# A change to a kernel

A Trainium2 kernel in Tile. Each change is traced through the code before it is run; then its result is given, and at the end why.

## The inputs

From the reference program:

~~~python
D_MODEL = 1024
BATCH = 1
SEQ = 256
DEPTH = 4
GRID_W = 64
CTX_LEN = 256
N_MIXERS = 3
N_A = (DEPTH + 2) // 3
N_B = (DEPTH + 1) // 3
N_C = DEPTH // 3
ALPHA = (2.0 * DEPTH) ** 0.25
BETA_INIT = (8.0 * DEPTH) ** -0.25
D_FF = 4 * D_MODEL
EPS = 1e-6
LN_EPS = 1e-5
H_A = 8
DK_A = D_MODEL // H_A
DV_A = D_MODEL // H_A
KEY_A = H_A * DK_A
VAL_A = H_A * DV_A
CONV_CH_A = 2 * KEY_A + VAL_A
IN_A = CONV_CH_A + VAL_A + 4 * H_A
CONV_K = 5
CHUNK_A = 64
H_B = 8
DH_B = D_MODEL // (2 * H_B)
DV_B = 2 * DH_B
QK_B = 2 * H_B * DH_B
IN_B = 2 * QK_B + H_B * DV_B
Q_BLOCK = 128
ROPE_BASE = 10000.0
H_C = 4
DQK_C = D_MODEL // (2 * H_C)
DV_C = D_MODEL // H_C
QK_C = H_C * DQK_C
VAL_C = H_C * DV_C
IN_C = 2 * QK_C + 2 * VAL_C + 4 * H_C
CHUNK_C = 64
kernel_name = 'hybrid_gdn_diffattn_mlstm_deepnorm_dit'
~~~

The reference program's inputs, by name, type and shape:

~~~text
x: float32 [1, 256, 1024]
c: float32 [1, 1024]
ctx: float32 [1, 256, 1024]
c_ctx: float32 [1024]
w_mod: float32 [4, 1024, 6144]
b_mod: float32 [4, 6144]
ln_g: float32 [4, 2, 1024]
ln_b: float32 [4, 2, 1024]
w_in_a: float32 [2, 1024, 4128]
conv_a: float32 [2, 5, 3072]
a_log_a: float32 [2, 2, 8]
dt_bias_a: float32 [2, 2, 8]
norm_a: float32 [2, 128]
w_out_a: float32 [2, 1024, 1024]
w_in_b: float32 [1, 1024, 3072]
lam_b: float32 [1, 4, 64]
subln_b: float32 [1, 128]
w_out_b: float32 [1, 1024, 1024]
w_in_c: float32 [1, 1024, 3088]
gate_bias_c: float32 [1, 4, 4]
norm_c: float32 [1, 1024]
w_out_c: float32 [1, 1024, 1024]
w1: float32 [4, 1024, 4096]
w2: float32 [4, 4096, 1024]
~~~

## The kernel

This version passes the check below. Parts that the changes do not touch are left out, as marked.

~~~python
import math
from contextlib import ExitStack
import numpy as np
import concourse.bass as bass
import concourse.tile as tile
from concourse import mybir
from concourse._compat import with_exitstack
F32 = mybir.dt.float32
F32R = mybir.dt.float32r
I32 = mybir.dt.int32
AF = mybir.ActivationFunctionType
ALU = mybir.AluOpType
AX = mybir.AxisListType
P = 128
D = 1024
NT = 512
NS = 256
DEPTH = 4
ALPHA = (2.0 * DEPTH) ** 0.25
EPS = 1e-6
LN_EPS = 1e-5
LAM_INIT = 0.8 - 0.6 * math.exp(-0.3)
NEG = -1.0e30
LO, HI = slice(0, NT), slice(NT, 2 * NT)
CTX = slice(0, NS)
LAT = slice(NS, NT)
STREAM = (CTX, LAT)
# ... lines 28 to 35 stand in the diff
for _name, _w in (("b_mod", 4 * 48), ("ln_g", 64), ("ln_b", 64), ("conv", 240), ("norm_a", 2), ("a_log", 32),
                  ("dt_bias", 32), ("subln", 1), ("lam", 256), ("gate_bias", 16), ("norm_c", 8), ("c", 16)):
    OFF[_name] = _n
    _n += _w
NPAR = _n
COFF = {}
_n = 0
for _name in ("ident", "tri_f", "tri_b", "neg_f", "neg_b", "ones"):
# ... lines 44 to 46 left out
def c128(c):
    return slice(128 * c, 128 * c + 128)
def span(streams):
    return slice(0, NT) if len(streams) == 2 else STREAM[streams[0]]
class Net:
    def __init__(self, ctx, tc, ins, out, layers, dbg):
        self.tc, self.nc, self.ins, self.out, self.dbg = tc, tc.nc, ins, out, dbg
        self.layers = layers
        mk = lambda name, bufs, **k: ctx.enter_context(tc.tile_pool(name=name, bufs=bufs, **k))
        self.const = mk("const", 1)
        self.small = mk("small", 2)
        self.wp = mk("wp", 3)
# ... lines 59 to 61 left out
    def u(self, name, cols=1024):
        return self.up.tile([P, cols], F32, tag="u", name=name)
    def ps(self, name="psd", tag="d"):
        return self.psp.tile([P, NT], F32, tag=tag, name=name, bufs={"d": 3, "s": 3, "o": 2}[tag])
    def sm(self, name, n, bufs=2):
        return self.small.tile([P, n], F32, tag=name, name=name, bufs=bufs)
    def cst(self, name):
        return self.cons[:, COFF[name]:COFF[name] + 128]
    def par(self, name, i, n=1):
        return self.pars[:, OFF[name] + i:OFF[name] + i + n]
    def wblock(self, src, keep=False):
        nc = self.nc
        with self.tc.high_priority(offset=WPRI):
            raw = self.wp.tile([P, 1024], F32, tag="raw", name="raw", bufs=WRAW)
            nc.sync.dma_start(out=raw, in_=src)
            if keep:
                hi, lo = (self.u(n)[:, :].bitcast(F32R) for n in ("khi", "klo"))
            else:
                hi, lo = (self.wp.tile([P, 1024], F32R, tag=n, name=n, bufs=WHL)[:, :] for n in ("whi", "wlo"))
            nc.scalar.copy(hi, raw)
            nc.vector.tensor_tensor(out=lo, in0=raw, in1=hi.bitcast(F32), op=ALU.subtract)
        return hi, lo
    def dense(self, w, act, ps, streams=BOTH):
        nc = self.nc
        hi, lo = w
        c = span(streams)
        for k in range(8):
            rh, rl = act[k]
            s = c128(k)
            nc.tensor.matmul(ps[:, c], hi[:, s], rh[:, c], start=k == 0, stop=False)
            nc.tensor.matmul(ps[:, c], hi[:, s], rl[:, c], start=False, stop=False)
            nc.tensor.matmul(ps[:, c], lo[:, s], rh[:, c], start=False, stop=k == 7)
    def proj(self, src, act, streams=BOTH):
        ps = self.ps()
# ... lines 96 to 106 stand in the diff
        self.nc.vector.tensor_tensor(out=lo, in0=src, in1=hi.bitcast(F32), op=ALU.subtract)
    def new_act(self, nm, n=8):
        r = []
        for _ in range(n):
            t = self.u(nm)
            r.append((t[:, HI].bitcast(F32R), t[:, LO].bitcast(F32R)))
        return r
    def setup(self):
        nc = self.nc
        self.cons = self.const.tile([P, NCONST], F32, name="cons")
        self.pars = self.const.tile([P, NPAR], F32, name="pars")
        nc.scalar.dma_start(out=self.pars, in_=self.ins["params"])
        nc.scalar.dma_start(out=self.cons, in_=self.ins["consts"])
        c16 = self.par("c", 0, 16)
        th = self.sm("th", 16, 1)
        nc.scalar.activation(th, c16, AF.Tanh, scale=0.5)
        nc.vector.scalar_tensor_tensor(out=th, in0=th, scalar=1.0, in1=c16, op0=ALU.add, op1=ALU.mult)
        self.sil = self.const.tile([P, 8, 32], F32, name="sil")
# ... lines 125 to 130 stand in the diff
        for v in (LN_EPS, EPS):
            self.bias[v] = self.const.tile([P, 1], F32, name=f"bias{len(self.bias)}")
            nc.vector.memset(self.bias[v], v)
        def scaled(name, src, f):
            t = self.const.tile([P, src.shape[1]], F32, name=name)
            nc.vector.tensor_scalar(out=t, in0=src, scalar1=f, scalar2=None, op0=ALU.mult)
            return t
        self.lng = scaled("lng", self.par("ln_g", 0, 64), -0.5)
        self.lnag = scaled("lnag", self.par("ln_g", 0, 64), -0.5 * ALPHA)
        self.lnab = scaled("lnab", self.par("ln_b", 0, 64), ALPHA)
        self.convh = scaled("convh", self.par("conv", 0, 240), 0.5)
        self.normh = scaled("normh", self.par("norm_a", 0, 2), 0.5)
        self.normch = scaled("normch", self.par("norm_c", 0, 8), 0.5)
        self.gsub = scaled("gsub", self.par("subln", 0), 1.0 - LAM_INIT)
        self.mod = {}
        self.lag = []
    def later(self, n, f, *a):
        self.lag.append([n, f, a])
    def tick(self):
        now = [e for e in self.lag if e[0] <= 1]
        self.lag = [[n - 1, f, a] for n, f, a in self.lag if n > 1]
        for _, f, a in now:
            f(*a)
# ... lines 154 to 191 stand in the diff
            else:
                o = (li * 2 + lnk) * 8
                nc.vector.scalar_tensor_tensor(out=a[:, ss], in0=sc, scalar=1.0, in1=self.lng[:, o:o + 8], op0=ALU.add, op1=ALU.mult)
                nc.vector.scalar_tensor_tensor(out=b[:, ss], in0=sc, scalar=1.0, in1=self.par("ln_b", o, 8), op0=ALU.add, op1=ALU.mult)
                nc.vector.tensor_tensor(out=b[:, ss], in0=b[:, ss], in1=sh, op=ALU.add)
        return a, b
    def emit_h(self, m, b, s, aff, act):
        i = 8 * s + b
        c = STREAM[s]
        hi, lo = act[b]
        if b % 4 == 0:
            self.hf = self.u("hf")
        hf = self.hf[:, 256 * (b % 4):256 * (b % 4) + 256]
        self.nc.vector.tensor_scalar(out=hf, in0=m, scalar1=aff[0][:, i:i + 1], scalar2=aff[1][:, i:i + 1], op0=ALU.mult, op1=ALU.add)
        self.split(hf, hi[:, c], lo[:, c])
    def start_x(self, li):
        nc = self.nc
        xs = []
        for b in range(0, 8, 2):
# ... lines 211 to 222 stand in the diff
        c = span(streams)
        self.xa = []
        for b in range(0, 8, 2):
            t = self.u("xa")
            v = t.rearrange("p (b t) -> p b t", b=2)
            nc.gpsimd.dma_start(out=v[:, :, c], in_=(self.ins["x"] if first else self.spill)[:, b:b + 2, c])
            if first:
                nc.scalar.mul(v[:, :, c], v[:, :, c], ALPHA)
            self.xa += [t[:, LO], t[:, HI]]
    def residual(self, ps, li, j, b, s, acc=None):
        nc = self.nc
        c = STREAM[s]
        x = self.xa[b][:, c]
        nc.vector.scalar_tensor_tensor(out=x, in0=ps[:, c], scalar=self.mvec(li, s, j, b, 1), in1=x, op0=ALU.mult, op1=ALU.add)
        if acc is not None and b:
            nc.vector.tensor_tensor(out=acc, in0=self.xa[0][:, c] if b == 1 else acc, in1=x, op=ALU.add)
    def layer_norm(self, li, lnk, s, acc, aff, act, spill=None):
        nc = self.nc
        c = STREAM[s]
# ... lines 242 to 251 left out
        rt = self.u("rs", NT)
        r, t = rt[:, CTX], rt[:, LAT]
# ... lines 254 to 258 left out
        base = (li * 2 + lnk) * 8
        for b in range(8):
            x = xa[b][:, c]
            nc.vector.tensor_tensor(out=x, in0=x, in1=r, op=ALU.mult)
            if act is None:
                nc.vector.tensor_scalar(out=x, in0=x, scalar1=self.lng[:, base + b:base + b + 1], scalar2=self.par("ln_b", base + b),
                                        op0=ALU.mult, op1=ALU.add)
                nc.sync.dma_start(out=self.out[:, b], in_=x)
            else:
                self.emit_h(x, b, s, aff, act)
# ... lines 269 to 272 left out
    def out_norm(self, srcs, operand, li, gate, lnk, streams, aff, act, spill=None):
        kept = {}
        for s in streams:
            acc = self.u("acc", NS)
            for b in range(8):
                if b in kept:
                    w = kept[b]
                else:
                    w = self.wblock(srcs[b], keep=len(streams) == 2 and b < KEEP)
                    if len(streams) == 2 and b < KEEP:
                        kept[b] = w
                ps = self.ps()
                self.dense(w, operand, ps, (s,))
                self.residual(ps, li, gate, b, s, acc)
            self.layer_norm(li, lnk, s, acc, aff, act, spill)
    def rsqrt_small(self, x, n, name):
        nc = self.nc
        y, t, h = (self.sm(name + k, n) for k in "yth")
# ... lines 291 to 293 left out
        for _ in range(3):
# ... lines 295 to 297 left out
        return y
    def mlp(self, li, act, streams, aff, nact, spill):
        nc = self.nc
        cs = span(streams)
        for qt in range(4):
# ... lines 303 to 309 stand in the diff
                r = self.u("relu", NT)[:, cs]
                nc.scalar.activation(r, ps[:, cs], AF.Relu)
                nc.scalar.activation(r, r, AF.Square)
                self.split(r, hi[:, cs], lo[:, cs])
            if qt == 3:
                self.out_norm([self.ins["w2"][li, qt, b] for b in range(8)], u, li, 5, 1, streams, aff(), nact, spill)
                break
            for b in range(8):
                ps = self.proj(self.ins["w2"][li, qt, b], u, streams)
                for s in streams:
                    self.residual(ps, li, 5, b, s)
    def run(self):
        self.setup()
        L = self.layers
        act = self.start_x(L[0])
        for n, li in enumerate(L):
            last = n == len(L) - 1
# ... lines 327 to 335 stand in the diff
            w = self.ins[("w_out_a", "w_out_b", "w_out_c")[kind]]
# ... lines 337 to 352 stand in the diff
        nc = self.nc
        e, z, q = (self.sm(name + k, n, 1) for k in "ezq")
        nc.scalar.activation(e, x, AF.Abs)
        nc.scalar.activation(e, e, AF.Exp, scale=-1.0)
        nc.vector.tensor_scalar(out=z, in0=e, scalar1=2.0, scalar2=None, op0=ALU.add)
# ... lines 358 to 367 left out
    def gdn_gates(self, j, ps, G):
        nc = self.nc
        rows = self.u("grow", NT)
        nc.scalar.copy(rows[0:32, :], ps[0:32, :])
        tp = self.ps("gtp", "s")
        for c in range(4):
            nc.tensor.transpose(tp[:, 32 * c:32 * c + 32], rows[0:32, c128(c)], self.cst("ident")[0:32, 0:32])
        src = tp[:, 0:128].rearrange("p (c d w g h) -> p c w d g h", c=4, d=2, w=2, g=2)
        dgh = lambda t, c: t[:, 16 * c:16 * c + 16].rearrange("p (g d h) -> p d g h", g=2, d=2)
        nat = lambda n: self.par(n, 16 * j, 16).rearrange("p (d g h) -> p d g h", d=2, g=2)
        a, beta, g = self.sm("ga", 64, 1), self.sm("beta", 64, 1), self.sm("gg", 64, 1)
        yield
        for c in range(4):
            nc.vector.tensor_tensor(out=dgh(a, c), in0=src[:, c, 0], in1=nat("dt_bias"), op=ALU.add)
            nc.scalar.activation(dgh(beta, c), src[:, c, 1], AF.Tanh, scale=0.5)
        nc.vector.tensor_scalar(out=beta, in0=beta, scalar1=0.5, scalar2=0.5, op0=ALU.mult, op1=ALU.add)
        sp = self.softplus(a, 64, "gs")
        ea = self.sm("gea", 16, 1)
        nc.scalar.activation(dgh(ea, 0), nat("a_log"), AF.Exp)
        for c in range(4):
            cs = slice(16 * c, 16 * c + 16)
# ... lines 389 to 392 left out
        for d, tri in enumerate(("tri_f", "tri_b")):
            nc.tensor.matmul(dv(cp[:, 0:64], d), self.cst(tri), dv(g, d), start=True, stop=True)
        nc.tensor.matmul(cp[:, 64:128], self.cst("ones"), g, start=True, stop=True)
        gc, egl, edl, neg = (self.sm(n, 64, 1) for n in ("gc", "egl", "edl", "neg"))
# ... lines 397 to 404 left out
        nc.tensor.transpose(tp2[0:64, 0:128], gc, self.cst("ident"))
# ... lines 406 to 410 left out
    def conv_silu(self, j, blk, ps, out, streams):
        nc = self.nc
        cs, n = span(streams), len(streams)
# ... lines 414 to 419 left out
        for t in (0, 1, 3, 4):
            d = t - 2
            o = slice(max(0, -d), NS - max(0, d))
            i = slice(max(0, d), NS - max(0, -d))
# ... lines 424 to 429 left out
    def norms(self, src, chunks, dst, i, mul, add):
        nc = self.nc
        a, b = 128 * chunks[0], 128 * chunks[-1] + 128
        sq = self.u("nsq", NT)
        nc.scalar.activation(sq[:, a:b], src[:, a:b], AF.Square)
        ps = self.ps("nps", "s")
        for c in chunks:
            nc.tensor.matmul(ps[:, c:c + 1], sq[:, c128(c)], self.cst("ones")[:, 0:1], start=True, stop=True)
        nc.vector.tensor_scalar(out=dst.rearrange("p (c h) -> p c h", c=4)[:, chunks[0]:chunks[-1] + 1, i],
                                in0=ps[:, chunks[0]:chunks[-1] + 1], scalar1=mul, scalar2=add, op0=ALU.mult, op1=ALU.add)
    def gdn_inverse(self, bn):
# ... lines 441 to 444 left out
        sl = lambda n, s=32: slice(s * n, s * n + s)
        for d, b, q, lo in quad:
            for hf in range(2):
                nc.scalar.copy(cv[sl(q), 16 * lo + 8 * hf:16 * lo + 8 * hf + 8, :], bn[d][hf][sl(b), :, sl(b)])
# ... lines 449 to 458 left out
        for j in range(31):
            r, c = 31 - j, j + 1
            t3 = tmp[:, 0:r * c].rearrange("p (i c) -> p i c", i=r)
            nc.vector.tensor_tensor(out=t3, in0=G3[:, j + 1:32, j:j + 1].to_broadcast([P, r, c]),
                                    in1=W3[:, j:j + 1, 0:c].to_broadcast([P, r, c]), op=ALU.mult)
# ... lines 464 to 473 left out
        for d, b, q, lo in quad:
            pq, pb = sl(q), sl(b)
            for hf in range(2):
                nc.scalar.copy(bn[d][hf][pb, :, pb], R[d][pq, 16 * lo + 8 * hf:16 * lo + 8 * hf + 8, :])
            if b // 2 == d:
                nc.scalar.copy(T64[pb, :, 32 * (b % 2):32 * (b % 2) + 32], R[1 - d][pq, sl(lo, 16), :])
            elif b == 2 - d:
                nc.scalar.copy(T32[pb], R[1 - d][pq, sl(lo, 16), :])
# ... lines 482 to 487 left out
        qs = self.u("qs", NT)
# ... lines 489 to 502 left out
        for d, r, c in pairs:
            for hf in range(2):
                nc.scalar.copy(bn[d][hf][sl(r), :, sl(c)], x1v[sl(r), 8 * hf:8 * hf + 8])
# ... lines 506 to 508 left out
        H = (slice(0, 64), slice(64, 128))
        for hf in range(2):
            q2 = self.ps("q2", "s")
            q2v = b3(q2, 8)
            q2s = self.u("q2s", NT)
            q2sv = b3(q2s, 8)
            for i in range(8):
                for d in range(2):
                    nc.tensor.matmul(q2v[H[1 - d], i, :], bn[d][hf][H[d], i, H[1 - d]], T64[H[d], 8 * hf + i, :], start=True, stop=True)
# ... lines 518 to 526 left out
    def gdn_prep(self, g, G, st):
        nc = self.nc
        ss = st["ss"]
# ... lines 530 to 541 left out
    def gdn_chain(self, g, G, st, chunks):
# ... lines 543 to 549 left out
        for c in range(4):
            hf, m0 = c // 2, 4 * (c % 2)
# ... lines 552 to 560 left out
            for d in range(2):
                for h in range(4):
                    hh = c128(4 * d + h)
                    nc.vector.scalar_tensor_tensor(out=e[:, hh], in0=e[:, hh], scalar=col("gc", c, d, h),
                                                   in1=self.cst(("neg_f", "neg_b")[d]), op0=ALU.subtract, op1=ALU.min)
            nc.scalar.activation(e, e, AF.Exp)
            for d in range(2):
                if m0 == 0:
                    bn[d][hf] = t8("bn")
                    if c in chunks:
                        qkm[d][hf] = t8("qkm")
                for h in range(4):
                    i = (2 * c + d) * 4 + h
                    nc.vector.scalar_tensor_tensor(out=bn[d][hf][:, m0 + h, :], in0=kk[:, c128(h)], scalar=nb[:, i:i + 1],
                                                   in1=e[:, c128(4 * d + h)], op0=ALU.mult, op1=ALU.mult)
                if c in chunks:
                    nc.vector.tensor_tensor(out=qkm[d][hf][:, m0:m0 + 4, :], in0=qk.rearrange("p (h x) -> p h x", h=4),
# ... lines 578 to 580 left out
    def gc_row(self, G, c, g, d=None, out=None):
        r0, n = (8 * (2 * c + g), 8) if d is None else (8 * (2 * c + g) + 4 * d, 4)
        e = self.u("row") if out is None else out
        self.nc.gpsimd.dma_start(out=e.rearrange("p (x t) -> p x t", x=n),
                                 in_=G["drow"][r0:r0 + n, :].unsqueeze(0).to_broadcast([P, n, 128]))
# ... lines 586 to 600 left out
    def gdn_scan(self, g, j, G, st, chunks):
# ... lines 602 to 604 left out
        ms = self.sm("oms", 16)
        S, ops, seen, ob = [None, None], {}, {}, {}
        for s in range(4):
# ... lines 608 to 611 left out
            if s == 0:
                X = [[vR(h, cc[d]) for h in range(4)] for d in range(2)]
            else:
                kp = []
                for d in range(2):
# ... lines 617 to 619 left out
                    kp.append(p)
                xt = self.u("X")
                X = [[xt[:, c128(4 * d + h)] for h in range(4)] for d in range(2)]
                for d in range(2):
                    for h in range(4):
                        nc.vector.scalar_tensor_tensor(out=X[d][h], in0=kp[d][:, c128(h)], scalar=col("neg", cc[d], d, h),
                                                       in1=vR(h, cc[d]), op0=ALU.mult, op1=ALU.add)
            ys = []
            for d in range(2):
                c = cc[d]
                yp = self.ps("yp", "s")
                for h in range(4):
                    nc.tensor.matmul(yp[:, c128(h)], bn[d][c // 2][:, 4 * (c % 2) + h, :], X[d][h], start=True, stop=True)
# ... lines 633 to 641 left out
                ys.append(y)
# ... lines 643 to 682 left out
    def gdn_norm(self, sx, st, ms, o):
        nc = self.nc
        q8 = slice(8 * sx, 8 * sx + 8)
# ... lines 686 to 691 left out
    def gdn_gate(self, sx, j, st):
        nc = self.nc
        o = st["on"][sx]
        for h in range(4):
            if h % 2 == 0:
                tp = self.ps("otp", "s")
            for ci in range(2):
                nc.tensor.transpose(tp[:, c128(2 * (h % 2) + ci)], o[:, c128(4 * ci + h)], self.cst("ident"))
            z = st["z"][h][:, STREAM[sx]]
# ... lines 701 to 704 left out
            hi, lo = st["o"][h]
            self.split(z, hi[:, STREAM[sx]], lo[:, STREAM[sx]])
        yield
    def gdn(self, j, li, act, need):
        nc = self.nc
        streams = BOTH if need else (1,)
# ... lines 711 to 723 stand in the diff
            self.later(2, self.norms, t[:, LO], (0, 1, 2, 3), st["ss"], i, 1.0, EPS)
            if i == 3:
# ... lines 726 to 732 stand in the diff
        def v_job(g, i):
            st = sts[g]
            t = self.u("kv")
            st["kv"].append(t)
            ps = self.proj(src[j, 16 + 4 * g + i], act)
            v = self.conv_silu(j, 16 + 4 * g + i, ps, None, BOTH)
            self.later(2, natural, t, st, i, v)
        def natural(t, st, i, v):
            for half, m in ((0, st["kq"][i]), (1, v)):
                tp = self.ps("ktp", "s")
                for c in range(4):
                    nc.tensor.transpose(tp[:, c128(c)], m[:, c128(c)], self.cst("ident"))
# ... lines 745 to 749 left out
        def z_job(g, i):
            if i % 2 == 0:
                self.zt = self.u("z")
            t = self.zt[:, HI if i % 2 else LO]
            sts[g]["z"].append(t)
            ps = self.proj(src[j, 24 + 4 * g + i], act, streams)
            z = t[:, cs]
# ... lines 757 to 763 stand in the diff
        ns = len(streams)
        for i in range(3):
            k_job(0, i)
        self.weave([(k_job, 0, 3)] + jobs(q_job, 0), [gates], 1)
# ... lines 768 to 774 stand in the diff
        def step():
            while live:
                try:
                    next(live[0])
                    return
                except StopIteration:
                    live.pop(0)
        for w, (f, g, i) in enumerate(jobs):
            f(g, i)
            self.tick()
            for _ in range(n if w >= wait else 0):
                step()
        self.flush()
        while live:
            step()
    def v_block(self, src, act):
        nc = self.nc
        ws = [self.wblock(src[kp], keep=True) for kp in range(4)]
        for t in range(4):
            ps = self.ps()
            for k in range(8):
                hi, lo = ws[k // 2]
                w = slice(512 * (k % 2), 512 * (k % 2) + 512)
                nc.tensor.matmul(ps, act[k][0][:, c128(t)], hi[:, w], start=k == 0, stop=False)
                nc.tensor.matmul(ps, act[k][1][:, c128(t)], hi[:, w], start=False, stop=False)
                nc.tensor.matmul(ps, act[k][0][:, c128(t)], lo[:, w], start=False, stop=k == 7)
            yield t, ps
    def rope_evac(self, ps, out, rope, scale):
# ... lines 803 to 805 left out
        nc.vector.stream_shuffle(sw, ps[:, LAT], [(k + 16) % 32 for k in range(32)])
        nc.vector.scalar_tensor_tensor(out=out[:, LAT], in0=ps[:, LAT], scalar=scale, in1=rope[:, 0:NS], op0=ALU.mult, op1=ALU.mult)
        nc.vector.scalar_tensor_tensor(out=sw, in0=sw, scalar=scale, in1=rope[:, NS:2 * NS], op0=ALU.mult, op1=ALU.mult)
        nc.vector.tensor_tensor(out=out[:, LAT], in0=out[:, LAT], in1=sw, op=ALU.add)
    def att_scores(self, qk, nlam):
# ... lines 811 to 814 left out
        for qt in range(4):
            n = 256 if qt < 2 else 512
            e = ce[:, 512 * qt:512 * qt + 512] if qt < 2 else self.u("el")
            mx, z = self.sm("mx", 2, 4), self.sm("z2", 2, 4)
            for t in range(2):
                sp = self.ps("sp", "s")[:, 0:n]
                h = slice(64 * t, 64 * t + 64)
                nc.tensor.matmul(sp, q[h, c128(qt)], k[h, 0:n], start=True, stop=True)
                nc.vector.tensor_reduce(out=mx[:, t:t + 1], in_=sp, op=ALU.max, axis=AX.X, negate=True)
# ... lines 824 to 828 left out
            res.append(e[:, 0:n])
            yield res
    def att_values(self, h, res, v, o, ms):
        nc = self.nc
        aT = []
        for s in range(2):
            t = self.u("aT").rearrange("p (k q) -> p k q", q=NS)
            for q2 in range(2):
# ... lines 837 to 839 left out
                for kt in range(nk):
                    nc.tensor.transpose(tp[:, c128(kt)], e[:, c128(kt)], self.cst("ident"))
                nc.scalar.copy(t[:, 0:nk, c128(q2)], tp[:, 0:128 * nk].rearrange("p (k q) -> p k q", q=128))
                yield
            aT.append(t)
# ... lines 845 to 854 left out
    def att_finish(self, os, ms, res):
# ... lines 856 to 859 left out
        for i in range(4):
# ... lines 861 to 864 left out
            for qt in range(4):
                nc.tensor.transpose(tp[:, c128(qt)], os[i][:, c128(qt)], self.cst("ident"))
            t = self.u("ao")
            hi, lo = t[:, HI].bitcast(F32R), t[:, LO].bitcast(F32R)
            nc.scalar.mul(hi, tp, self.gsub)
            nc.vector.scalar_tensor_tensor(out=lo, in0=tp, scalar=self.gsub, in1=hi.bitcast(F32), op0=ALU.mult, op1=ALU.subtract)
            res.append((hi, lo))
            yield
    def attention(self, j, li, act, need):
        nc = self.nc
        rope = self.u("rope", NT)
        nc.gpsimd.dma_start(out=rope, in_=self.ins["rope"])
        lam = self.par("lam", 0, 256)
        lt, ls, nlam = self.sm("lamt", 64, 1), self.sm("lams", 2, 1), self.sm("nlam", 1, 1)
        for i in range(2):
            nc.vector.scalar_tensor_tensor(out=lt, in0=lam[:, 128 * i:128 * i + 64], scalar=1.0, in1=lam[:, 128 * i + 64:128 * i + 128],
                                           op0=ALU.mult, op1=ALU.mult, accum_out=ls[:, i:i + 1])
        nc.scalar.activation(ls, ls, AF.Exp)
# ... lines 883 to 893 stand in the diff
        def v_job(g):
            for t, ps in self.v_block(self.ins["w_v_b"][g], act):
                nc.scalar.copy(vals[t][:, 512 * g:512 * g + 512], ps)
                yield
        def s_job(h):
            for sc[h] in self.att_scores(qk.pop(h), nlam):
                yield
        def t_job(h):
            if h % 4 == 0:
                om[h // 4] = [], self.sm("ams", 16)
            os, ms = om[h // 4]
            if h % 2 == 0:
                self.onat = self.u("onat")
# ... lines 907 to 913 stand in the diff
        run(s_job(0))
# ... lines 915 to 924 stand in the diff
            next(s, None)
            next(t, None)
# ... lines 927 to 934 stand in the diff
            next(fin, None)
            if h == 3:
                fin = self.att_finish(*om[0], out)
        run(fin)
        run(self.att_finish(*om[1], out))
        return out
    def mlstm_gates(self, ps, G):
        nc = self.nc
        ident = self.cst("ident")
        rows = self.u("mrow", NT)
        nc.scalar.copy(rows[0:32, :], ps[0:32, :])
        tp = self.ps("mtp", "s")
        for t in range(4):
            nc.tensor.transpose(tp[:, 32 * t:32 * t + 32], rows[0:32, c128(t)], ident[0:32, 0:32])
        src = tp[:, 0:128].rearrange("p (t r) -> p t r", t=4)
        gn = self.sm("mgn", 64, 1)
        nc.vector.tensor_tensor(out=gn.rearrange("p (t r) -> p t r", t=4), in0=src[:, :, 0:16],
                                in1=self.par("gate_bias", 0, 16).unsqueeze(1).to_broadcast([P, 4, 16]), op=ALU.add)
        gv = gn.rearrange("p (t d w h) -> p t d w h", t=4, d=2, w=2)
        v3 = lambda x: x.rearrange("p (d t h) -> p d t h", d=2, t=4)
        nf, lsum, bc, R = (self.sm(n, 32, 1) for n in ("mnf", "mls", "mbc", "mR"))
# ... lines 956 to 962 left out
        for d, tri in enumerate(("tri_f", "tri_b")):
            nc.tensor.matmul(cp[:, 16 * d:16 * d + 16], self.cst(tri), lf[:, 16 * d:16 * d + 16], start=True, stop=True)
        nc.tensor.matmul(cp[:, 32:64], self.cst("ones"), lf, start=True, stop=True)
# ... lines 966 to 977 left out
        for d in range(2):
            for t in range(4):
                nc.tensor.matmul(rp[32 * d:32 * d + 4, c128(t)], v3(R)[:, d, t], ident, start=True, stop=True)
        Mt = self.u("mM")
        M, rb = Mt[:, LO], Mt[:, HI]
        for q in (slice(0, 4), slice(32, 36)):
# ... lines 984 to 986 left out
        scan(slice(0, 4), slice(0, NT), 0.0)
        scan(slice(32, 36), slice(255, None, -1), 0.0)
        scan(slice(32, 36), slice(511, 255, -1), M[32:36, 0:1])
        yield
        drow = self.dram.tile([4, 2, 512], F32, tag="mdr", name="mdr")
        em = self.sm("mem", 32, 1)
        nM = self.u("mnM", NT)
        for d in range(2):
            q = slice(32 * d, 32 * d + 4)
# ... lines 996 to 998 left out
            for t in range(4):
                nc.tensor.transpose(mp[:, 4 * t:4 * t + 4], M[q, c128(t)], ident[q, 32 * d:32 * d + 4])
# ... lines 1001 to 1003 left out
    def mlstm_weights(self, h, q, k, G):
# ... lines 1005 to 1007 left out
        nc.gpsimd.dma_start(out=nm.rearrange("p (d t) -> p d t", d=2), in_=G["drow"][h:h + 1].to_broadcast([P, 2, 512]))
# ... lines 1009 to 1012 left out
        for jt in range(4):
# ... lines 1014 to 1017 left out
            elif jt == 2:
                for i in range(2):
                    nc.tensor.matmul(kq[:, STREAM[i]], k[:, c128(2 + i)], q[:, LAT], start=True, stop=True)
            o = 0 if jt < 2 else 256 * (jt - 2) - 256
            wt = self.u("mw")
            W.append(wt)
            for d in range(2):
# ... lines 1025 to 1028 left out
                nc.vector.scalar_tensor_tensor(out=w[:, dg], in0=m[:, dg], scalar=rj, in1=self.cst(("neg_f", "neg_b")[d]),
# ... lines 1030 to 1036 left out
    def mlstm_values(self, h, W, va, G, hs, ms):
# ... lines 1038 to 1040 left out
        for it in range(4):
            for d in range(2):
# ... lines 1043 to 1047 left out
                den = self.sm("den", 1, 4)
# ... lines 1049 to 1059 left out
    def mlstm_finish(self, h, hs, ms, th, out):
# ... lines 1061 to 1067 left out
        for vb in range(2):
            tp = self.ps("htp", "s")
            for it in range(4):
                nc.tensor.transpose(tp[:, c128(it)], hv[:, it, c128(vb)], self.cst("ident"))
            x = th[:, HI if vb else LO]
            out += self.new_act("mo", 1)
            hi, lo = out[-1]
            g = self.normch[:, 2 * h + vb:2 * h + vb + 1]
            nc.vector.scalar_tensor_tensor(out=x, in0=x, scalar=1.0, in1=tp, op0=ALU.add, op1=ALU.mult)
            nc.scalar.mul(hi, x, g)
            nc.vector.scalar_tensor_tensor(out=lo, in0=x, scalar=g, in1=hi.bitcast(F32), op0=ALU.mult, op1=ALU.subtract)
            yield
    def mlstm(self, j, li, act, need):
# ... lines 1081 to 1093 stand in the diff
            else:
                nc.scalar.copy(qk[h][:, HI], ps)
        def o_job(h, vb):
            ps = self.proj(src[8 + 2 * h + vb], act)
            if vb == 0:
                th[h] = self.u("mth")
            nc.scalar.activation(th[h][:, HI if vb else LO], ps, AF.Tanh, scale=0.5)
        def w_job(h):
            for W[h] in self.mlstm_weights(h, qk[h][:, LO], qk[h][:, HI], G):
                yield
        def t_job(h):
            hs, ms = self.u("hs"), self.sm("mms", 4)
# ... lines 1106 to 1112 stand in the diff
            for t, ps in self.v_block(self.ins["w_v_c"][g], act):
# ... lines 1114 to 1120 stand in the diff
            o_job(h, 0)
            next(w, None)
            o_job(h, 1)
            next(w, None)
# ... lines 1125 to 1140 stand in the diff
@with_exitstack
def kernel_body(ctx: ExitStack, tc: tile.TileContext, ins, out, layers=(0, 1, 2, 3), dbg=None, cls=Net):
    cls(ctx, tc, ins, out, layers, dbg).run()
def _cols(a):
    return np.ascontiguousarray(a.reshape(-1, P).T)
def _rep(a):
    return np.broadcast_to(a.reshape(1, -1), (P, a.size))
def _blocks(w):
    k, m = w.shape
    a = w.reshape(k // 1024, 8, P, m // P, P)
    return np.ascontiguousarray(a.transpose(3, 0, 2, 1, 4)).reshape(m // P, k // 1024, P, 1024)
def _moving(w):
    k, m = w.shape
    a = w.reshape(4, 2, P, m // 512, 512)
    return np.ascontiguousarray(a.transpose(3, 0, 2, 1, 4)).reshape(m // 512, 4, P, 1024)
def _consts():
    c = np.zeros((P, NCONST), np.float32)
    i = np.arange(P)
    put = lambda n, a: c.__setitem__((slice(None), slice(COFF[n], COFF[n] + a.shape[1])), a)
    put("ident", np.eye(P, dtype=np.float32))
    put("tri_f", (i[:, None] <= i[None, :]).astype(np.float32))
    put("tri_b", (i[:, None] >= i[None, :]).astype(np.float32))
    put("neg_f", np.where(i[:, None] <= i[None, :], 0.0, NEG).astype(np.float32))
    put("neg_b", np.where(i[:, None] >= i[None, :], 0.0, NEG).astype(np.float32))
    put("ones", np.ones((P, P), np.float32))
    t = np.arange(NS)
    pos = np.stack([t // 64, t % 64]).astype(np.float32)
    half = 32
    inv = (np.float32(10000.0) ** (-np.arange(0, half, 2, dtype=np.float32) / np.float32(half))).astype(np.float32)
    d = i % 64
    ang = pos[d // 32] * inv[d % 16][:, None]
    sign = np.where((d % 32) < 16, -1.0, 1.0).astype(np.float32)[:, None]
    return c, np.concatenate([np.cos(ang).astype(np.float32), np.sin(ang).astype(np.float32) * sign], 1)
def prepare(x, c, ctx, c_ctx, w_mod, b_mod, ln_g, ln_b, w_in_a, conv_a, a_log_a, dt_bias_a, norm_a, w_out_a,
            w_in_b, lam_b, subln_b, w_out_b, w_in_c, gate_bias_c, norm_c, w_out_c, w1, w2):
# ... lines 1176 to 1182 stand in the diff
    put("ln_g", _cols(ln_g))
    put("ln_b", _cols(ln_b))
    put("conv", np.ascontiguousarray(conv_a.reshape(2, 5, 24, P).transpose(3, 0, 2, 1)).reshape(P, 240))
    put("norm_a", _cols(norm_a))
    put("a_log", _rep(a_log_a))
# ... lines 1188 to 1192 left out
    put("c", np.ascontiguousarray(np.stack([c_ctx, c[0]]).reshape(2, 8, P).transpose(2, 1, 0)).reshape(P, 16))
    f["params"] = p
    f["consts"], f["rope"] = _consts()
    ga = np.zeros((2, 1024, P), np.float32)
    ga[:, :, :32] = w_in_a[:, :, 4096:4128]
    f["w_in_a"] = np.stack([_blocks(np.concatenate([w_in_a[j, :, :4096], ga[j]], 1))[:, 0] for j in range(2)])
    f["w_qk_b"] = _blocks(w_in_b[0, :, :2048])[:, 0]
    f["w_v_b"] = _moving(w_in_b[0, :, 2048:])
    gc = np.zeros((1024, P), np.float32)
    gc[:, :16] = w_in_c[0, :, 3072:3088]
    f["w_qkog_c"] = _blocks(np.concatenate([w_in_c[0, :, :1024], w_in_c[0, :, 2048:3072], gc], 1))[:, 0]
    f["w_v_c"] = _moving(w_in_c[0, :, 1024:2048])
    f["w_out_a"] = np.stack([_blocks(w_out_a[j])[:, 0] for j in range(2)])
    f["w_out_b"] = _blocks(w_out_b[0])[None, :, 0]
    f["w_out_c"] = _blocks(w_out_c[0])[None, :, 0]
    f["w1"] = np.stack([_blocks(w1[i])[:, 0] for i in range(DEPTH)])
    f["w2"] = np.stack([_blocks(w2[i]).transpose(1, 0, 2, 3) for i in range(DEPTH)])
    return f
def kernel(**inputs):
    import concourse.bacc as _bacc
    from concourse.bass_utils import run_bass_kernel_spmd as _run
    arrays = prepare(**{k: np.asarray(v) for k, v in inputs.items()})
    nc = _bacc.Bacc("TRN2", target_bir_lowering=False, num_devices=1)
    ins, feed = {}, {}
    for name, a in arrays.items():
        a = np.ascontiguousarray(a)
        feed[f"in_{name}_dram"] = a
        ins[name] = nc.dram_tensor(f"in_{name}_dram", a.shape, mybir.dt.from_np(a.dtype), kind="ExternalInput").ap()
    out = nc.dram_tensor("out_0_dram", (P, 8, NS), F32, kind="ExternalOutput").ap()
    with tile.TileContext(nc) as tc:
        kernel_body(tc, ins, out)
    r = _run(nc, [feed], core_ids=[0])
    y = r.results[0]["out_0_dram"]
    return np.ascontiguousarray(y.transpose(1, 0, 2).reshape(D, NS).T).reshape(1, NS, D)
~~~

## The check

Each version is built for the chip and then run in the instruction-level simulator with its race detector on. The run must end, and the outputs must be finite and agree with the reference within bounds. A version can fail by a data race, a semaphore race, a deadlock, NaN or inf, wrong values, a read of memory that it has not written, or a refusal by the build. The simulator fills memory that was never written with NaN and refuses most reads of bytes that still belong to an earlier tile. Tile gives a tile its slot at its first write; tiles of one tag take their slots in the order in which the code first writes them, while other ready work may be reordered; a deadlock over slots is found when the kernel is built. The race detector takes semaphore waits and drains, with what follows from them, as order. Queue order serves between TensorE's matmuls and transposes, except in the row-tile case below; on another engine it does not order a compute instruction's write after an earlier compute instruction's read, whatever the distance. It also counts as data races, when nothing orders them, two engines on one PSUM bank and 32-partition quadrant, reads included; two matmuls from different row tiles of one tiling mode into one bank and quadrant; and two Pool instructions in which different Q7 cores both read or both write the same 16 partitions, the cores being counted from each operand's start partition. A wait on an engine's compute instruction covers its earlier compute instructions. Most reads of SBUF or PSUM bytes last written under another tensor's name are refused, padding included.

## Change 1, to the kernel above

~~~diff
--- before.py
+++ after.py
@@ -28,8 +28,9 @@
 BOTH = (0, 1)
 WPRI = 300
 NU = 37
-WRAW, WHL, WM = 3, 2, 3
+WRAW, WHL, WM = 2, 2, 4
 KEEP = 6
+NFIRST = 6
 ORDER = ((0, 1, 2, 3), (1, 0, 3, 2))
 OFF = {}
 _n = 0
@@ -96,11 +97,18 @@
         self.dense(self.wblock(src), act, ps, streams)
         return ps
     def proj_first(self, srcs, act):
+        nc = self.nc
         ws = [self.wblock(s, keep=True) for s in srcs]
-        pss = [self.ps(tag="d" if i < 3 else "o") for i in range(len(srcs))]
-        for s in BOTH:
-            for w, ps in zip(ws, pss):
-                self.dense(w, act, ps, (s,))
+        pss = [self.ps(tag="dddoos"[i]) for i in range(len(srcs))]
+        for w, ps in zip(ws, pss):
+            self.dense(w, act, ps, (0,))
+        for k in range(8):
+            rh, rl = act[k]
+            s = c128(k)
+            for (hi, lo), ps in zip(ws, pss):
+                nc.tensor.matmul(ps[:, LAT], hi[:, s], rh[:, LAT], start=k == 0, stop=False)
+                nc.tensor.matmul(ps[:, LAT], hi[:, s], rl[:, LAT], start=False, stop=False)
+                nc.tensor.matmul(ps[:, LAT], lo[:, s], rh[:, LAT], start=False, stop=k == 7)
         return pss
     def split(self, src, hi, lo):
         self.nc.scalar.copy(hi, src)
@@ -125,6 +133,8 @@
         nc.vector.memset(self.sil, 0.0)
         nc.vector.tensor_scalar(out=self.sil[:, :, 0:2], in0=th.rearrange("p (k s) -> p k s", s=2), scalar1=0.5,
                                 scalar2=None, op0=ALU.mult)
+        self.sel = self.const.tile([P, 2], F32, name="sel")
+        nc.vector.tensor_reduce(out=self.sel, in_=self.cst("ident").rearrange("p (g x) -> p x g", g=4)[:, 0:2], op=ALU.add, axis=AX.X)
         self.onesd = self.const.tile([P, 128], F32, name="onesd")
         nc.vector.memset(self.onesd, 1.0 / D)
         self.bias = {}
@@ -154,38 +164,38 @@
     def flush(self):
         while self.lag:
             self.tick()
-    def emit_mod(self, li, jp):
+    def mod_chunk(self, li, v, hf):
         nc = self.nc
         if li not in self.mod:
             self.mod[li] = self.sm("mod", 96)
-        m = self.mod[li].rearrange("p (s j) -> p s j", s=2)
         ps = self.ps("modps", "s")
-        for k in range(8):
-            for hf in range(2):
-                w = self.wp.tile([P, 1024], F32, tag="wm", name="wm", bufs=WM)
-                nc.sync.dma_start(out=w, in_=self.ins["w_mod"][li, jp, k, hf])
-                for g in (2 * hf, 2 * hf + 1):
-                    nc.tensor.matmul(ps[32 * g:32 * g + 32, :], self.sil[:, k, :], w[:, 512 * (g % 2):512 * (g % 2) + 512],
-                                     start=k == 0, stop=k == 7, tile_position=(0, 32 * g))
-        sb = self.u("modsb", 512)
+        ws = []
+        for g in range(4):
+            w = self.wp.tile([P, 1024], F32, tag="wm", name="wm", bufs=WM)
+            nc.sync.dma_start(out=w, in_=self.ins["w_mod"][li, v, hf, g])
+            ws.append(w)
+        for i in range(2):
+            for g in range(4):
+                nc.tensor.matmul(ps[32 * g:32 * g + 32, :], self.sil[:, 2 * g + i, :], ws[g][:, 512 * i:512 * i + 512],
+                                 start=i == 0, stop=i == 1, tile_position=(0, 32 * g))
+        sb = self.u("modsb", NT)
         nc.scalar.copy(sb, ps)
         pt = self.ps("modpt", "s")
         for t in range(4):
-            nc.tensor.transpose(pt[:, c128(t)], sb[:, c128(t)], self.cst("ident"))
-        src = pt.rearrange("p (t g s) -> p t g s", t=4, g=4)
-        for s in range(2):
-            dst = m[:, s, 16 * jp:16 * jp + 16].rearrange("p (g t) -> p t g", g=4)
-            bm = self.par("b_mod", li * 48 + 16 * jp, 16).rearrange("p (g t) -> p t g", g=4)
-            nc.vector.tensor_tensor(out=dst, in0=src[:, :, :, s], in1=bm, op=ALU.add)
+            nc.tensor.matmul(pt[:, 2 * t:2 * t + 2], sb[:, c128(t)], self.sel, start=True, stop=True)
+        o = 8 * v + 4 * hf
+        nc.vector.tensor_tensor(out=self.mod[li].rearrange("p (s j) -> p s j", s=2)[:, :, o:o + 4],
+                                in0=pt[:, 0:8].rearrange("p (t s) -> p s t", s=2),
+                                in1=self.par("b_mod", li * 48 + o, 4).unsqueeze(1).to_broadcast([P, 2, 4]), op=ALU.add)
     def mvec(self, li, s, j, b=0, n=8):
         o = 48 * s + 8 * j + b
         return self.mod[li][:, o:o + n]
-    def affine(self, li, lnk, nli, j):
-        nc = self.nc
-        a, b = self.sm("affA", 16), self.sm("affB", 16)
+    def affine(self, li, lnk, nli, j, ab=None, b0=0, n=8):
+        nc = self.nc
+        a, b = ab or (self.sm("affA", 16), self.sm("affB", 16))
         for s in BOTH:
-            ss = slice(8 * s, 8 * s + 8)
-            sh, sc = self.mvec(nli, s, j), self.mvec(nli, s, j + 1)
+            ss = slice(8 * s + b0, 8 * s + b0 + n)
+            sh, sc = self.mvec(nli, s, j, b0, n), self.mvec(nli, s, j + 1, b0, n)
             if lnk is None:
                 nc.vector.tensor_scalar(out=a[:, ss], in0=sc, scalar1=1.0, scalar2=None, op0=ALU.add)
                 nc.vector.tensor_copy(b[:, ss], sh)
@@ -211,12 +221,15 @@
             x = self.u("x0")
             nc.scalar.dma_start(out=x.rearrange("p (b t) -> p b t", b=2), in_=self.ins["x"][:, b:b + 2])
             xs += [x[:, LO], x[:, HI]]
-        self.emit_mod(li, 0)
-        aff = self.affine(li, None, li, 0)
         act = self.new_act("h")
-        for s in BOTH:
-            for b in range(8):
-                self.emit_h(xs[b][:, STREAM[s]], b, s, aff, act)
+        aff = self.sm("affA", 16), self.sm("affB", 16)
+        for hf in range(2):
+            for v in (0, 1):
+                self.mod_chunk(li, v, hf)
+            self.affine(li, None, li, 0, aff, 4 * hf, 4)
+            for s in BOTH:
+                for b in range(4 * hf, 4 * hf + 4):
+                    self.emit_h(xs[b][:, STREAM[s]], b, s, aff, act)
         return act
     def load_res(self, first, streams):
         nc = self.nc
@@ -303,7 +316,7 @@
             u = self.new_act("u")
             first = []
             if qt == 0 and len(streams) == 2:
-                first = self.proj_first([self.ins["w1"][li, f] for f in range(4)], act)
+                first = self.proj_first([self.ins["w1"][li, f] for f in range(NFIRST)], act)
             for f in range(8):
                 ps = first[f] if f < len(first) else self.proj(self.ins["w1"][li, qt * 8 + f], act, streams)
                 hi, lo = u[f]
@@ -327,9 +340,12 @@
             need = not last
             kind, j = li % 3, li // 3
             streams = BOTH if need else (1,)
-            self.todo = [(li, 1), (li, 2)]
+            if n == 0:
+                self.todo = [(li, v, hf) for v in range(2, 6) for hf in range(2)]
+            if need:
+                self.todo += [(L[n + 1], v, hf) for v in range(6) for hf in range(2)]
             o = self.mix(kind, j, li, act, need)
-            self.fill(2)
+            self.fill(20)
             self.load_res(n == 0, streams)
             aff = self.affine(li, 0, li, 3)
             act = self.new_act("h")
@@ -337,16 +353,15 @@
             self.out_norm([w[j, b] for b in range(8)], o, li, 2, 0, streams, aff, act)
             nact, spill = None, None
             if not last:
-                self.emit_mod(L[n + 1], 0)
                 nact = self.new_act("h")
                 spill = self.dram.tile([P, 8, NT], F32, tag="spill", name="spill")
             self.mlp(li, act, streams, lambda: None if last else self.affine(li, 1, L[n + 1], 0), nact, spill)
             self.spill = spill
             act = nact
     def fill(self, n=1):
-        for _ in range(n):
-            if self.todo:
-                self.emit_mod(*self.todo.pop(0))
+        for c in self.todo[:n]:
+            self.mod_chunk(*c)
+        self.todo = self.todo[n:]
     def mix(self, kind, j, li, act, need):
         return getattr(self, ("gdn", "attention", "mlstm")[kind])(j, li, act, need)
     def softplus(self, x, n, name):
@@ -711,13 +726,15 @@
         chunks = (0, 1, 2, 3) if need else (2, 3)
         cs = span(streams)
         src = self.ins["w_in_a"]
-        first = self.proj_first([src[j, b] for b in (8, 9, 10, 32)], act)
+        first = self.proj_first([src[j, b] for b in (8, 9, 10, 32, 11, 0)[:NFIRST]], act)
         G = {}
         sts = [dict(kq=[], kv=[], z=[], o=[], on={}, ss=self.sm("ss", 16), qe=self.sm("qe", 16)) for _ in range(2)]
         gates = self.gdn_gates(j, first[3], G)
+        pre = dict(zip(((8, 0), (8, 1), (8, 2), None, (8, 3), (0, 0)), first))
         def k_job(g, i):
             st = sts[g]
-            ps = first[i] if g == 0 and i < 3 else self.proj(src[j, 8 + 4 * g + i], act)
+            ps = pre.pop((8, i), None) if g == 0 else None
+            ps = ps or self.proj(src[j, 8 + 4 * g + i], act)
             t = self.u("kq")
             st["kq"].append(t)
             self.conv_silu(j, 8 + 4 * g + i, ps, t[:, LO], BOTH)
@@ -726,7 +743,8 @@
                 self.later(6, self.gdn_prep, g, G, st)
         def q_job(g, i):
             st = sts[g]
-            ps = self.proj(src[j, 4 * g + i], act, streams)
+            ps = pre.pop((0, i), None) if g == 0 else None
+            ps = ps or self.proj(src[j, 4 * g + i], act, streams)
             t = st["kq"][i]
             self.conv_silu(j, 4 * g + i, ps, t[:, HI], streams)
             self.later(2, self.norms, t[:, HI], chunks, st["qe"], i, EPS * 128.0, EPS * EPS * 128.0)
@@ -757,7 +775,7 @@
             nc.scalar.activation(z, ps[:, cs], AF.Tanh, scale=0.5)
             nc.vector.scalar_tensor_tensor(out=z, in0=z, scalar=1.0, in1=ps[:, cs], op0=ALU.add, op1=ALU.mult)
         jobs = lambda f, g: [(f, g, i) for i in range(4)]
-        mods = [(lambda *_: self.fill(1), 0, 0)]
+        mods = [(lambda *_: self.fill(2), 0, 0)]
         ch = [self.gdn_chain(g, G, sts[g], chunks) for g in range(2)]
         sc = [self.gdn_scan(g, j, G, sts[g], chunks) for g in range(2)]
         gt = [self.gdn_gate(s, j, sts[g]) for g in range(2) for s in streams]
@@ -768,7 +786,7 @@
         self.weave(jobs(v_job, 0) + jobs(k_job, 1) + jobs(q_job, 1), [ch[0]], 2, 2)
         self.weave([], [sc[0]], 1)
         self.weave(jobs(v_job, 1) + jobs(z_job, 0) + jobs(z_job, 1), [ch[1]], 2, 0)
-        self.weave(mods * 2, [sc[1]] + gt, 8)
+        self.weave(mods * 10, [sc[1]] + gt, 1)
         return sts[0]["o"] + sts[1]["o"]
     def weave(self, jobs, gens, n, wait=0):
         live = list(gens)
@@ -883,11 +901,11 @@
         nc.vector.tensor_tensor(out=nlam, in0=ls[:, 1:2], in1=ls[:, 0:1], op=ALU.subtract)
         nc.vector.tensor_scalar(out=nlam, in0=nlam, scalar1=-LAM_INIT, scalar2=None, op0=ALU.add)
         src = self.ins["w_qk_b"]
-        first = self.proj_first([src[b] for b in (0, 8, 1, 9)], act)
+        first = self.proj_first([src[b] for b in (0, 8, 1, 9, 2, 10)[:NFIRST]], act)
         qk, v, sc, om, out = {}, {}, {}, {}, []
         vals = [self.u("v") for _ in range(4)]
         def p_job(h, i):
-            ps = first[2 * h + i] if h < 2 else self.proj(src[8 * i + h], act)
+            ps = first[2 * h + i] if 2 * h + i < NFIRST else self.proj(src[8 * i + h], act)
             if i == 0:
                 qk[h] = self.u("qk")
             self.rope_evac(ps, qk[h][:, HI if i else LO], rope, 1.0 if i else 64.0 ** -0.5)
@@ -907,7 +925,8 @@
             os.append(self.onat[:, 512 * (h % 2):512 * (h % 2) + 512])
             yield from self.att_values(h, sc.pop(h), vals, os[-1], ms)
         run = lambda *g: [None for x in g for _ in x]
-        for h in range(2):
+        ahead = NFIRST // 2
+        for h in range(ahead):
             for i in range(2):
                 p_job(h, i)
         run(v_job(0))
@@ -915,10 +934,10 @@
         fin = iter(())
         vg = v_job(1)
         for h in range(8):
-            if h + 2 < 8:
-                p_job(h + 2, 0)
+            if h + ahead < 8:
+                p_job(h + ahead, 0)
             else:
-                self.fill(1)
+                self.fill(2)
             s = s_job(h + 1) if h < 7 else iter(())
             t = t_job(h)
             next(s, None)
@@ -927,8 +946,10 @@
             next(t, None)
             if h < 4:
                 next(vg, None)
-            if h + 2 < 8:
-                p_job(h + 2, 1)
+            if h + ahead < 8:
+                p_job(h + ahead, 1)
+            else:
+                self.fill(2)
             run(s)
             run(t)
             next(fin, None)
@@ -1081,13 +1102,14 @@
         nc = self.nc
         src = self.ins["w_qkog_c"]
         G, qk, W, th, out = {}, {}, {}, {}, []
-        first = self.proj_first([src[b] for b in (0, 4, 1, 16)], act)
+        first = self.proj_first([src[b] for b in (0, 4, 1, 16, 5, 2)[:NFIRST]], act)
         gates = self.mlstm_gates(first[3], G)
+        pre = dict(zip(((0, 0), (0, 1), (1, 0), None, (1, 1), (2, 0)), first))
         va = [self.u("va", 1028).rearrange("p (h v) -> p h v", h=4) for _ in range(4)]
         for t in range(4):
             nc.gpsimd.memset(va[t][:, :, 256:257], 1.0)
         def p_job(h, i):
-            ps = first[2 * h + i] if 2 * h + i < 3 else self.proj(src[4 * i + h], act)
+            ps = pre.pop((h, i), None) or self.proj(src[4 * i + h], act)
             if i == 0:
                 qk[h] = self.u("qk")
                 nc.scalar.mul(qk[h][:, LO], ps, 128.0 ** -0.5)
@@ -1106,7 +1128,7 @@
             yield from self.mlstm_values(h, W.pop(h), va, G, hs, ms)
             yield from self.mlstm_finish(h, hs, ms, th.pop(h), out)
         run = lambda *g: [None for x in g for _ in x]
-        for h, i in ((0, 0), (0, 1), (1, 0)):
+        for h, i in ((0, 0), (0, 1), (1, 0), (1, 1), (2, 0)):
             p_job(h, i)
         next(gates)
         for g in range(2):
@@ -1114,7 +1136,6 @@
                 nc.scalar.copy(va[t][:, 2 * g:2 * g + 2, 0:256], ps.rearrange("p (h v) -> p h v", h=2))
                 next(gates, None)
         run(gates)
-        p_job(1, 1)
         run(w_job(0))
         for h in range(4):
             w = w_job(h + 1) if h < 3 else iter(())
@@ -1125,16 +1146,18 @@
             t = t_job(h)
             next(t)
             next(t)
-            if h + 2 < 4:
+            if 1 < h + 2 < 4 and h:
                 p_job(h + 2, 0)
-            else:
-                self.fill(1)
+            elif h:
+                self.fill(2)
             next(w, None)
             next(t)
             next(t)
             next(w, None)
             if h + 2 < 4:
                 p_job(h + 2, 1)
+            else:
+                self.fill(2)
             run(w)
             run(t)
         return out
@@ -1176,7 +1199,7 @@
     f = {}
     tok = np.concatenate([ctx[0], x[0]], 0)
     f["x"] = np.ascontiguousarray(tok.T.reshape(8, P, NT).transpose(1, 0, 2))
-    f["w_mod"] = np.ascontiguousarray(w_mod.reshape(DEPTH, 8, P, 3, 2, 1024).transpose(0, 3, 1, 4, 2, 5))
+    f["w_mod"] = np.ascontiguousarray(w_mod.reshape(DEPTH, 4, 2, P, 6, 2, 512).transpose(0, 4, 5, 1, 3, 2, 6)).reshape(DEPTH, 6, 2, 4, P, 1024)
     p = np.zeros((P, NPAR), np.float32)
     put = lambda n, a: p.__setitem__((slice(None), slice(OFF[n], OFF[n] + a.shape[1])), a)
     put("b_mod", _cols(b_mod))
~~~

### Trace

1. Hunks in order.
- Constants: WRAW 3→2, WM 3→4, NFIRST=6. The wp pool keeps 2+4+4 = 10 slots of 4 KiB, as 3+4+3 before.
- `proj_first`: six kept weights (12 "u" tiles), PSUM tags d,d,d,o,o,s; the LAT pass becomes k-outer.
- `setup`: new const `sel` [P,2].
- `mod_chunk` replaces `emit_mod`: 4 "wm" tiles, two "s" banks, one "u" tile, writes 4 columns per stream of "mod".
- `affine`: optional `ab`, `b0`, `n`.
- `start_x`: two halves of mod, affine and emit_h.
- `mlp`: `proj_first` with six blocks.
- `run`/`fill`: the todo list holds the next layer's chunks; `fill(20)`.
- gdn, attention, mlstm: six first projections, `pre`, more `fill` calls.
- `prepare`: new `w_mod` layout.

2. `w_mod` layout. Row = 256g+128i+p, column = 1024v+512hf+c. The transpose (0,4,5,1,3,2,6) gives (li,v,hf,g,p,i,c), so `w_mod[li,v,hf,g]` is [P, i·512+c]. The matmul pairs `sil[:, 2*g+i, :]` with `ws[g][:, 512*i:...]`, contraction chunk k=2g+i. Quadrant g holds the partial sum over k=2g,2g+1. `start=i == 0` clears only its own quadrant, by the Trainium skill, PSUM — Partial Sum Buffer. All four are column tiles at row 0, and all 128×512 elements are written before `nc.scalar.copy(sb, ps)`. Four live "wm" tiles fit WM=4.

3. `sel`. `"p (g x) -> p x g"` with g=4, x=0:2, summed over g: sel[p,x]=1 where p%32==x. `cons` is loaded earlier in `setup`. `pt[:, 2t:2t+2]` = Σ_p sb[p,128t+m]·sel[p,s], the sum of the four quadrants' row s. Each matmul is a single start/stop group; data of earlier columns stays, and only `pt[:, 0:8]` is read, all written. Output column 8v+4hf+t matches `mvec` (8j+b) and `b_mod` index li·48+o+t. One PSUM input, one SBUF input: legal. Only this add writes "mod".

4. `affine` and `start_x`. hf=0 writes mod columns 0:4 and 8:12; `affine(..., 0, 4)` reads j=0 and j=1 at b0=0, the same columns. hf=1 gives 4:8 and 12:16. `emit_h` makes a new `hf` tile at b=0 and b=4, the first b of each half. The `else` branch uses 8-wide slices and is only called with defaults b0=0, n=8.

5. Todo list and "mod" slots (bufs 2). Layer 0: 8+12 = 20 chunks; `mods * 10` with `fill(2)` uses 20, and `fill(20)` sweeps any rest before `affine(li, 0, li, 3)`. Layers 1 and 2 add 12; layer 3 has none. mod[2] is first written in layer 1's mix and needs mod[0]'s slot, whose last reader is the layer-0 MLP residual, already earlier. Two live at most; closed.

6. Accumulation in `proj_first`. Six tiles are six banks, so the interleaved k loop keeps one group per bank. LAT's `start` clears the bank's bits after CTX has its `stop`; CTX data stays. For layer 3, `q_job` takes `ps` with both streams computed and reads LAT only.

7. PSUM slots, "s" has 3. `first[5]` now holds one "s" slot, and `first[3]`, `first[4]` both "o" slots.
- mlp: all six are read in f order by `Relu`, with no allocation between; f=6 takes "d" after first[0] is freed.
- attention: `ahead`=3 consumes all six before `v_job(0)`. h+3<8 for h=0..4 covers heads 3..7.
- mlstm: `pre` (0,0),(0,1),(1,0),(1,1),(2,0) map to src 0,4,1,5,2, equal to `src[4*i+h]`, all consumed before `next(gates)`. Loop: h=0 makes (2,1); h=1 makes (3,0),(3,1); h=2,3 fill. Every head is complete before its `w_job`.
- gdn: `first[5]` is read at `q_job(0,0)`, the second job of the weave with n=1. Before it: k_job 0..2; k_job(0,3), one `tick` (norms wait 2 ticks), one step of gates, which takes "gtp" (second slot). Then `q_job(0,0)` reads first[5]; the next tick runs three `norms`, each freed by its own vector op, in the third slot or the freed one. "gtp" is freed at step two. No cycle, provided the left-out lines of `conv_silu` read `ps` at once and take no "s" tile.
- `mod_chunk` inside the scan, attention and mlstm loops: modps is freed by the copy before modpt is needed, so one free "s" slot serves. Whether a generator yields holding all three lies in left-out lines.

8. "u" slots, NU=37, slightly over 4 KiB each; the four added khi/klo tiles matter. In `mlp` at qt=0: `act` 8, `xa` 4, kept weights 12 = 24. `u = self.new_act("u")` gets its slots at first write, in `split`, after the matmuls. All 12 weight tiles are counted as live together, since the LAT loop walks all six per k. First writes of one tag keep code order, so khi/klo come after the last `hf` tile of `layer_norm`; by then `o` (8) is read out by the last `dense`, and kept out_norm weights too. 24 plus acc/rs fits.
Mix entry: `nact` 8, 12 weights, `rope` 1; xa freed after the spill (lines left out), 4 more if not. At most about 26. The weights are freed by TensorE matmuls that wait on nothing later.

9. Longer lifetimes after the start. Attention with `ahead`=3 holds one more qk tile: act 8, vals 4, rope 1, v weights 8 (held through h=0..3), qk up to 4, scores about 3 per head × 2, aT 2, onat 2, modsb 1 later: about 35–36 at h=3. From h=4 the v weights are gone and "ao" tiles grow. The exact count needs left-out lines of `att_scores` and `att_values`; it is one above the earlier version and close to 37. In mlstm qk[2] is made earlier, beside v weights 8, act 8, va 4, qk 3, gate tiles: about 28. The tag is sized by va (1028 columns), unchanged. In gdn `modsb` appears ten times two during `sc[1]`, each short-lived, after act is freed by the last z_job.

10. WRAW=2. Each raw is freed by its copy and subtract, which need a khi/klo or whi/wlo slot. With step 8's room these complete without later work. The sync queue carries raw and wm loads in tag order; a wm load waits only on matmuls of the previous chunk, which precede it in code.

11. Weighing. No index, layout or unwritten-read fault was found; Tile orders the cross-engine bank accesses per tile. The remaining risks are a slot deadlock in "u" during attention (step 9) or "s" in gdn (step 7), possible only through unseen lines, and a build refusal of the 2-column fp32 matmul, about which the Trainium skill states no limit below 512. The riskiest new access is `first[5]` holding an "s" bank, closed by `pre.pop((0, i), None)` in the second weave job. The version is expected to pass.

Verdict before the run: it passes the check (chance of passing: 70 in 100).

### Result

The version passed the check.

## Why change 1 passed

A near version deadlocked:

~~~text
DeadlockException: Deadlock detected!
Tile raw_301 (needed by I-302, InstDMACopy from kernel.py::77) is waiting for a slot of tag 'raw' (without tag= or offset=, a tile's tag is its name) of pool 'wp' (bufs=3); all of that tag's slots are held by raw_283, raw_289, raw_295.
Tile wm_130 (needed by I-131, InstDMACopy from kernel.py::175) is waiting for a slot of tag 'wm' (without tag= or offset=, a tile's tag is its name) of pool 'wp' (bufs=3); all of that tag's slots are held by wm_124, wm_126, wm_128.
[cut]
~~~

From that version to this one:

~~~diff
--- before.py
+++ after.py
@@ -29,5 +29,5 @@
 WPRI = 300
 NU = 37
-WRAW, WHL, WM = 3, 2, 3
+WRAW, WHL, WM = 2, 2, 4
 KEEP = 6
 NFIRST = 6
~~~

The easiest place to break was the new `mod_chunk`. It loads four "wm" tiles (`for g in range(4)`) before any matmul, and the matmul loop runs `i` outside and `g` inside. `ws[0]` is last read at i=1, g=0, the fifth matmul, while the fourth (i=0, g=3) already needs `ws[3]`. The Trainium skill, TensorE: Matmul & The Clock Gate, states that matmuls start and end in program order. A tag has `bufs` slots, as the message shows, and a slot is freed only after its tile's last reader. All eight matmuls write the one PSUM tile `ps`, so Tile keeps them in the order written; all four tiles must therefore be live together, and `WRAW, WHL, WM = 2, 2, 4` gives them four slots.

The near version had WM=3. Its message shows wm_130 waiting while wm_124, wm_126 and wm_128 hold the three slots, and the waiting load is line 175, the `dma_start` in `mod_chunk`: `ws[3]` waits on `ws[0..2]`. The old `emit_mod` was safe with WM=3 because each `w` was read by its two matmuls right after its load. The raw_301 wait is likely a consequence: khi/klo follow `modsb` and `hf` in tag "u" write order, so the raw tiles are never freed. The message is cut and does not name that chain. This version passes with two raw slots. No chip run is shown.

The trace in hindsight. The deciding line is in step 2, "Four live "wm" tiles fit WM=4", though the step did not show why four must be live. Step 10's "a wm load waits only on matmuls of the previous chunk" holds, as to its slot, with WM=4. Step 9's "about 35–36 at h=3" agrees with its items: they sum to 35 without `modsb`, which is absent at h=3 since `fill` starts at h=5, and to 36 with it. Step 7 is false in "the next tick runs three `norms`": `k_job(0,3)` queues its `norms` before the first `tick`, so four run at the second tick; each is still freed by its own vector op. Steps 7, 8 and 9 rested on left-out lines or estimates. The pass settles the "u" and "s" slot doubts and the 2-column matmul's acceptance by the build.

To carry over. When a change moves several loads of one tag ahead of an interleaved matmul loop, count at each tile's first read that tile and the earlier-loaded tiles whose last read is still to come, and check that `bufs` is at least the largest such count.
